# A change to a kernel

A Trainium2 kernel in raw Bass. Each change is traced through the code before it is run; then its result is given, and at the end why.

## The inputs

From the reference program:

~~~python
D_MODEL = 1024
BATCH = 1
SEQ = 1024
DEPTH = 1
DEC_BATCH = 8
DEC_SEQ = 8
PAST_LEN = 4096
PAGE_SIZE = 128
HEAD_DIM = 64
W_A = D_MODEL // 2
W_B = D_MODEL // 4
W_C = D_MODEL // 4
W_MIX = W_A + W_B + W_C
H_A = W_A // HEAD_DIM
KV_A = 2
REP_A = H_A // KV_A
Q_COLS = H_A * HEAD_DIM
KV_COLS = KV_A * HEAD_DIM
L_CMP = 32
SEL_BLOCK = 64
TOP_K = 16
N_LOCAL_FORCED = 2
FORCE_SCORE = 1.0e4
WINDOW = 512
WIN_QBLK = 128
SEL_QBLK = 64
CONV_B = 31
GN_GROUPS = 4
CONV_C = 4
LRU_BLOCKS = 4
LRU_BW = W_C // LRU_BLOCKS
LRU_C = 8.0
NUM_BUCKETS = 32
MAX_DISTANCE = 128
SM_SCALE = HEAD_DIM ** -0.5
EPS = 1e-6
NEG = -1e30
_SIZES = (Q_COLS, KV_COLS, KV_COLS, KV_COLS, KV_COLS, KV_COLS, KV_COLS, 3 * H_A, W_A, 2 * W_B, W_B, W_C, W_C)
D_IN = Q_COLS + 6 * KV_COLS + 3 * H_A + W_A + 3 * W_B + 2 * W_C
kernel_name = 'hymba_nsa_conformer_rglru_step'
~~~

The reference program's inputs, by name, type and shape:

~~~text
x_prompt: float32 [1, 1024, 1024]
x_sample: float32 [8, 8, 1024]
cache_cmp_k: float32 [1, 320, 128, 2, 64]
cache_cmp_v: float32 [1, 320, 128, 2, 64]
cache_sel_k: float32 [1, 320, 128, 2, 64]
cache_sel_v: float32 [1, 320, 128, 2, 64]
cache_win_k: float32 [1, 8, 512, 2, 64]
cache_win_v: float32 [1, 8, 512, 2, 64]
state_conv_b: float32 [1, 8, 30, 256]
state_conv_c: float32 [1, 8, 3, 256]
state_rglru: float32 [1, 8, 256]
page_table: int32 [8, 32]
rel_bias: float32 [32, 8]
g_pre: float32 [1, 1024]
g_post: float32 [1, 1024]
w_in: float32 [1, 1024, 3096]
w_out: float32 [1, 1024, 1024]
w_cmp_k: float32 [1, 32, 64]
w_cmp_v: float32 [1, 32, 64]
conv_b_w: float32 [1, 31, 256]
conv_b_b: float32 [1, 256]
gn_gain: float32 [1, 256]
gn_bias: float32 [1, 256]
w_pw_b: float32 [1, 256, 256]
conv_c_w: float32 [1, 4, 256]
conv_c_b: float32 [1, 256]
w_lru_a: float32 [1, 4, 64, 64]
b_lru_a: float32 [1, 256]
w_lru_x: float32 [1, 4, 64, 64]
b_lru_x: float32 [1, 256]
lru_lambda: float32 [1, 256]
~~~

## The kernel

This version passes the check below. Parts that the changes do not touch are left out, as marked.

~~~python
from contextlib import ExitStack
import numpy as np
import concourse.bass as bass
from concourse import mybir
F32 = mybir.dt.float32
I32 = mybir.dt.int32
ALU = mybir.AluOpType
ACT = mybir.ActivationFunctionType
X = mybir.AxisListType.X
P = 128
D = 1024
T = 1024
NB = 8
DS = 8
# ... lines 15 to 19 left out
G = 2
R = 4
# ... lines 22 to 38 left out
Q = S
# ... lines 40 to 118 left out
def decode_selectors():
    row = np.arange(P)
    b2, g, t, r = row // Q, row // 32 % G, row // R % DS, row % R
    o = np.zeros((P, 4, 3, P), np.float32)
    for pr in range(4):
        bgt = ((2 * pr + b2) * G + g) * DS + t
        o[bgt, pr, 0, row] = 1.0
        o[row, pr, 1, bgt] = 1.0
        o[(2 * pr + b2) * DS + t, pr, 2, row] = 1.0
    return o.reshape(P, -1)
def program(nc, dram, outs, scratch):
    with ExitStack() as ctx:
# ... lines 131 to 140 left out
        def main(name, n=None, off=0):
            a = at[name] + off
            return MAIN[:, a:a + (sizes[name] - off if n is None else n)]
# ... lines 144 to 435 left out
        def dve_tables(dve):
# ... lines 437 to 442 left out
            for t in range(DS):
                u = slice(t % 4 * BUCKETS, (t % 4 + 1) * BUCKETS)
                for b2 in range(2):
                    dve.tensor_copy(tok_tab[u, t // 4, b2 * Q:(b2 + 1) * Q].rearrange("p (g t r) -> p g t r", g=G, r=R)[:, :, t, :],
# ... lines 447 to 839 left out
        kd_ld = [sem(f"kd_ld{b}") for b in range(2)]
        vd_ld = [sem(n) for n in ("vd_ld_even", "vd_ld_odd", "vd_ld_second")]
# ... lines 842 to 875 left out
        def sp_natural(sp):
            wait_natural(sp)
            def whole(s, o, done):
                sp.dma_start(outs[o][0, 0].rearrange("(n p) g d -> p n (g d)", p=P), nat[:, s, 0:NT, :]).then_inc(done, 16)
                sp.dma_start(outs[o + 1][0].rearrange("b t g d -> (b t) (g d)"), nat[0:S, s, 8, :]).then_inc(done, 16)
            def local(s, o, done):
                sp.dma_start(outs[o][0, 0].rearrange("(n p) g d -> p n (g d)", p=P), nat[:, s, NT - WIN // P:NT, :]).then_inc(done, 16)
                sp.dma_start(outs[o + 1][0, :, WIN - DS:].rearrange("b t g d -> b t (g d)"), nat[0:S, s, 8, :]).then_inc(done, 16)
# ... lines 884 to 1007 left out
        def pe_decode_gates(pe):
# ... lines 1009 to 1011 left out
            for pr in range(4):
                last = pe.matmul(mail_bank(M_TG)[:, pr * 24:(pr + 1) * 24], sel(pr, 2)[0:S, :], gate_t[:, :], start=True, stop=True)
# ... lines 1014 to 1020 left out
        def sel(pr, k):
            return selectors[:, (pr * 3 + k) * P:(pr * 3 + k + 1) * P]
# ... lines 1023 to 1052 left out
        def pe_importance(pe):
            pe.wait_ge(SEM["dc_pair"], 1)
            bank_free(pe, M_IMP)
            for pr in range(4):
                last = pe.matmul(mail_bank(M_IMP)[:, 0:NBLK], sel(pr, 1), pair4[:, pr, :], start=(pr == 0), stop=(pr == 3))
# ... lines 1058 to 1060 left out
            for pr in range(4):
                last = pe.transpose(mail_bank(M_DPT)[:, pr * P:(pr + 1) * P], scd[:, pr, :], ident)
# ... lines 1063 to 1079 left out
        def pe_masks(pe):
            pe.wait_ge(SEM["topk_done"], 1)
            bank_free(pe, M_MASK)
            for pr in range(4):
                last = pe.matmul(mail_bank(M_MASK)[:, pr * NBLK:(pr + 1) * NBLK], sel(pr, 0), topk[:, 0:NBLK], start=True, stop=True)
# ... lines 1085 to 1155 left out
        for i in ORDER:
            for c in [None] + [PARTS[n][1] for n in range(FIRST_PART[i], LAST_PART[i] + 1)]:
                places = BY_VALUES if c is None else BY_TURN
                at_place = next(x for x in places if x > at_place and x[0] >= done_batch(i) + (c is not None))
                SIDE.append((at_place, i, "cmp" if c is None else "weight", c))
# ... lines 1161 to 1322 left out
        def pool_pairs(pool):
            pool.wait_ge(SEM["za_silu"], 2)
            pool_wide(pool, 0)
            for n, m in enumerate(WEIGHTS):
# ... lines 1327 to 1329 left out
                if n == len(WEIGHTS) - 1:
                    keys_used(pool, 0, 3)
                    pool_keys(pool, 1, 0)
# ... lines 1333 to 1361 left out
        def pe_pairs(pe):
# ... lines 1363 to 1384 left out
            def values(k):
                i, c, br, k0, nk_, kind, r0, heads = STEPS[k]
                n = PART_OF[k]
                if k == 0:
                    pe.wait_ge(SEM["cmp_pt"], 2)
                if k == PARTS[n][2]:
                    if n in SECOND:
                        pe.wait_ge(SEM["side_sb"], sum(x[0][0] <= B_OF[k] for x in SIDE))
                    else:
                        free = max((m for m in range(n) if m not in SECOND), default=-1)
                        pe.wait_ge(SEM["o_sb2"], free + 1) if free >= 0 else None
                for g in range(G):
                    pe.wait_ge(SEM["t_sb"], 2 * k + g + 1)
                for e in range(nk_):
                    for g in range(G):
                        p = probt[:, k % 2, g, 0:width(k)].rearrange("p (h e q) -> p h e q", h=heads, e=nk_)[:, :, e, :]
                        o = values_bank(n)[g * HD:(g + 1) * HD, r0 * P:(r0 + heads) * P].rearrange("p (h q) -> p h q", h=heads)
                        last = pe.matmul(o, nat[:, br, k0 + e, g * HD:(g + 1) * HD], p, start=(e == 0), stop=(e == nk_ - 1))
                last.then_inc(SEM["pv_ps"], 1)
            natural_free(pe, 6)
            scores(BATCH[0][0])
            for h in range(2):
                pe.wait_ge(taken[(M_VN + h) % 2], (M_VN + h) // 2 + 1)
            pe_prompt_turn(pe)
            scores(BATCH[0][1])
            pe.wait_ge(SEM["cmp_pt"], 1)
            for b in range(TAIL + 1):
                for j, k in enumerate(batch(b - 1)):
                    values(k)
                    for m, item in enumerate(SIDE):
                        if item[0] == (b, 0, j):
                            pe_side(pe, m)
                for j in range(2):
                    for k in batch(b)[j:j + 1]:
                        turn(k)
                    for m, item in enumerate(SIDE):
                        if item[0] == (b, 1, j) and b < TAIL:
                            pe_side(pe, m)
                if b == len(BATCH) - 1:
                    pe_decode_keys_turn(pe, 0, 0)
                for k in batch(b + 1):
                    scores(k)
        TAIL_SIDES = [m for m, item in enumerate(SIDE) if item[0][0] == TAIL]
        NC = PAST // 512
        ROUNDS = 5
        QUARTERS = [(b2, g, 32 * (2 * b2 + g)) for b2 in range(2) for g in range(G)]
        def k_no(r, c):
            return r * (NC + 1) + c
        def p_no(p, c):
            return p * (NC + 2) + c
        def p_par(p, c):
            return p * ((NC + 2) // 2) + c // 2
        SLOTS = [(0, 1), (2, 3), (4, 5), (6, 7), (NC,)]
        def keys_used(eng, r, c):
            eng.wait_ge(SEM["kt_ps"], 2 * (k_no(r, c) + 1))
        def values_used(eng, p, c):
            eng.wait_ge(dv[c % 2], p_par(p, c) + 1)
        def after(r, d):
            return (r, SLOTS[d + 1]) if d + 1 < len(SLOTS) else (r + 1, SLOTS[0])
        def swapped(c):
            return c < NC and c % 2 == 1
        def swapped_to(r, c):
            return r * NC // 2 + min(c + 1, NC) // 2
        def dve_swapped_queries(dve):
            for g in range(G):
                there, here = slice((1 - g) * HD, (2 - g) * HD), slice(g * HD, (g + 1) * HD)
                dve.tensor_copy(qbd[there, :, 32 * g:32 * (g + 1)], qbd[here, :, 32 * g:32 * (g + 1)])
            dve.drain().then_inc(SEM["q_swapped"], 1)
        KEYS, TURNED, SCORED = [2 * ((len(ROUND) + n) % 3) for n in range(3)]
        def keys_bank(r, c, b2, n=1):
            return bank((TURNED if r == 0 and swapped(c) else KEYS) + b2, n)
        def shared(r, c):
            return swapped(c) and k_no(r, c) <= k_no(1, 1)
        def keys_before(r, c):
            if r == 0:
                return (r, c - 2) if c >= 2 else None
            return (r, c - 1) if c else (r - 1, NC)
        def turned_bank(c):
            return bank(TURNED + c % 2)
        def scores_bank(r, c):
            return bank(SCORED + k_no(r, c) % 2)
        def gather(p):
            o = bank(6 + p % 2)
            return o[:, 0:HD], o[:, HD:2 * HD], o[:, 2 * HD:3 * HD], o[:, 3 * HD:3 * HD + P], o[:, 3 * HD + P:3 * HD + P + 2 * DS]
        EXPS = [(0, 512), (512, 1024), (1024, 2048), (2048, 3072), (3072, PAST + DS), (NEW_W, SN)]
# ... lines 1470 to 1485 stand in the diff
            pool.wait_ge(SEM["nat_ps"], 9)
            pool.wait_ge(SEM["kc_ready"], 1)
            pool.wait_ge(SEM["vnt_ready"], 1)
            pool_values(pool, 0, 0)
        def pool_first_keys(pool):
            pool.wait_ge(taken[M_MASK % 2], M_MASK // 2 + 1)
            pool.wait_ge(SEM["cmp_pt_ps"], 1)
            pool.wait_ge(so_out, 16 * N_SO)
            pool.wait_ge(k_compressed, 2)
# ... lines 1495 to 1520 stand in the diff
                    sp.dma_start(dst[:, b2, :], dram[src][2 * pr + b2].rearrange("(p j) c -> p (j c)", p=P)).then_inc(ld, 16)
            sp.wait_ge(SEM["s_max"], 2 * NS)
            window(0, "win_k", kw_d, kw_ld)
            window(0, "win_v", vw_d, vw_ld)
            for rnd in range(4):
                if rnd < 3:
                    keys_used(sp, rnd, NC)
                    window(rnd + 1, "win_k", kw_d, kw_ld)
                if rnd == 3:
                    for h in range(2):
                        keys_used(sp, 3, 4 * h + 3)
                        for k in (2 * h, 4 + 2 * h):
                            sp.dma_start(wo[:, k:k + 2, :], dram["w_out"][:, k:k + 2, :]).then_inc(ld_wo[h], 16)
                if rnd >= 1:
                    values_used(sp, rnd - 1, NC)
                    window(rnd, "win_v", vw_d, vw_ld)
        def turned(eng, p, c):
            eng.wait_ge(SEM["dp_ps"], p_no(p, c) + 1)
            n = p_par(p, c)
            if n >= 1:
                eng.wait_ge(dv[c % 2], n)
            rows, w = (P, 512) if c <= NC else (2 * DS, 2 * P)
            o, i = ptd2[0:rows, c % 2, 0:w], turned_bank(c)[0:rows, 0:w]
            (eng.activation(o, i, ACT.Copy) if c % 2 == 0 else eng.tensor_copy(o, i)).then_inc(dp_sb[c % 2], 1)
        def act_decode(act):
            def keys(r, c):
                k = k_no(r, c)
                for b2 in range(2):
                    act.wait_ge(SEM["kt_ps"], 2 * k + b2 + 1)
                    if b2 == 0 and k >= 4:
                        act.wait_ge(SEM["sd_ps"], k - 3)
                    o, i = ktc[:, k % 4, b2, :], keys_bank(r, c, b2)
                    if shared(r, c) and b2 == 1:
                        act.activation(o[HD:2 * HD], i[0:HD], ACT.Copy)
                    if swapped(c):
                        o, i = o[0:HD], i[HD:2 * HD]
                    act.activation(o, i, ACT.Copy).then_inc(SEM["kt_act"], 1)
            def exp(p, n):
                sm = sms[p % 2]
                a, b = EXPS[n]
                if n == 0:
                    act.wait_ge(SEM["mx_sel"], p + 1)
                if n == 5:
                    act.wait_ge(SEM["mx_win"], p + 1)
                act.activation(sd[:, a:b], sd[:, a:b], ACT.Exp, bias=sm[:, 40:41] if n < 5 else sm[:, 41:42],
                               accum_out=sm[:, 28 + n:29 + n] if n < 5 else sm[:, 43:44]).then_inc(SEM["ex_d"], 1)
            keys(0, 0)
            n = len(PARTS) - 1
            i, c = PARTS[n][0:2]
            act.wait_ge(SEM["pv_ps"], NS)
            act.wait_ge(SEM["oz"], ORDER.index(i) - 1)
            act.activation(oraw[:, i % 2, c, :], values_bank(n), ACT.Copy).then_inc(SEM["o_sb2"], 1)
            keys(0, 1)
            for rnd in range(ROUNDS):
                r, p = rnd, rnd - 1
                for d in range(len(SLOTS)):
                    r2, chunks = after(r, d)
                    if r2 < 4:
                        keys(r2, chunks[0])
                    if p == 0 and d == 0:
                        act.wait_ge(SEM["oz"], NT)
                    if p >= 0:
                        turned(act, p, 2 * d)
                    if p >= 0 and d < NC // 2:
                        exp(p, 2 + d)
                    if r2 < 4 and len(chunks) > 1:
                        keys(r2, chunks[1])
                    if r < 4 and d == NC // 2:
                        exp(r, 0)
                        exp(r, 1)
        def dve_decode(dve):
            near = dec_bias[:, NCB:NCB + L_CMP * NEAR].rearrange("p (j e) -> p j e", e=NEAR)
            new = dec_bias[:, NCB + L_CMP * NEAR:NCB + L_CMP * NEAR + DS]
            win = dec_bias[:, NBIAS - WIN:]
            def mask(r):
                dve.tensor_copy(mask2.rearrange("p (n k) -> p n k", k=2),
                                halves[:, r * NBLK:(r + 1) * NBLK].rearrange("p (n o) -> p n o", o=1).to_broadcast([P, NBLK, 2]))
                dve.drain()
            def peak(r, c):
                peaks = sms[r % 2][:, 16:16 + NC + 3]
# ... lines 1601 to 1653 left out
            def keys(r, c):
                k = k_no(r, c)
                dve.wait_ge(SEM["kt_ps"], 2 * k + 2)
                if k >= 4:
                    dve.wait_ge(SEM["sd_ps"], k - 3)
                n = 1 if shared(r, c) else 2
                dve.tensor_copy(ktc[HD:2 * HD, k % 4, 0:n].rearrange("p b n -> p (b n)"), keys_bank(r, c, 0, n)[0:HD]).then_inc(SEM["kt_dve"], 1)
# ... lines 1661 to 1663 left out
            keys(0, 1)
            dve_side(dve, rest.pop(0))
            for rnd in range(ROUNDS):
# ... lines 1667 to 1669 left out
                for d, mine in enumerate(SLOTS):
# ... lines 1671 to 1681 left out
                    if r2 < 4 and len(chunks) > 1:
                        keys(r2, chunks[1])
# ... lines 1684 to 1690 left out
        def pe_decode_keys_turn(pe, r, c):
            if c in (0, NC // 2, NC):
                pe.wait_ge(kw_ld if c == NC else kd_ld[c // (NC // 2)], 32 * r + 32)
            before = keys_before(r, c)
            for b2 in range(2):
                src = kd[:, b2, c * 512:(c + 1) * 512] if c < NC else kw_d[:, b2, :]
                if before is not None:
                    pe.wait_ge(SEM["kt_act"], 2 * k_no(*before) + b2 + 1)
                    if b2 == 0 and swapped(before[1]):
                        pe.wait_ge(SEM["kt_dve"], swapped_to(*before))
                for j in range(4):
                    last = pe.transpose(keys_bank(r, c, b2)[:, j * P:(j + 1) * P], src[:, j * P:(j + 1) * P], ident)
                last.then_inc(SEM["kt_ps"], 1)
        def pe_decode(pe):
            def new_scores(r):
# ... lines 1706 to 1708 left out
                for b2, g, q in QUARTERS:
                    rows = slice(g * HD, (g + 1) * HD)
                    last = pe.matmul(gather(r)[4][q:q + 32, :], qbd[rows, 2 * r + b2, 32 * g:32 * (g + 1)],
                                     proj[rows, KS:KW + 1, (2 * r + b2) * DS + T:(2 * r + b2 + 1) * DS + T], start=True, stop=True)
                last.then_inc(SEM["sn_ps"], 1)
            def scores(r, chunks):
# ... lines 1715 to 1721 left out
                for b2, g, q in QUARTERS:
                    for c in chunks:
                        at_ = (1 - g if swapped(c) else g) * HD
                        last = pe.matmul(scores_bank(r, c)[q:q + 32, :], qbd[at_:at_ + HD, 2 * r + b2, 32 * g:32 * (g + 1)],
                                         ktc[at_:at_ + HD, k_no(r, c) % 4, b2, :], start=True, stop=True)
                        if (b2, g) == (1, G - 1):
# ... lines 1728 to 1741 left out
            def blocks(p):
# ... lines 1743 to 1745 left out
                for b2, g, q in QUARTERS:
                    pe.matmul(gather(p)[2][q:q + 32, :], ptd[:, p * P + q:p * P + q + 32], vcn[:, 2 * p + b2, g * HD:(g + 1) * HD], start=True, stop=True)
            def values(p, c):
                pe.wait_ge(dp_sb[c % 2], p_par(p, c) + 1)
                if c in (0, NC // 2, NC):
                    pe.wait_ge(vw_ld, 32 * p + 32) if c == NC else values_loaded(pe, p, c // (NC // 2))
                if c <= NC:
                    for j in range(4):
                        for b2, g, q in QUARTERS:
                            at_ = (4 * c + j) * P % 2048
                            v = values_half(p, c // (NC // 2))[:, b2, at_:at_ + P] if c < NC else vw_d[:, b2, j * P:(j + 1) * P]
                            last = pe.matmul(gather(p)[0 if c < NC else 1][q:q + 32, :], ptd2[:, c % 2, j * P + q:j * P + q + 32], v[:, g * HD:(g + 1) * HD],
                                             start=(c in (0, NC) and j == 0), stop=False)
                    last.then_inc(dv[c % 2], 1)
            def new_values(p, k):
                c = NC + 1
                pe.wait_ge(dp_sb[c % 2], p_par(p, c) + 1)
                for b2, g, q in QUARTERS:
                    last = pe.matmul(gather(p)[k][q:q + 32, :], ptd2[0:2 * DS, c % 2, k * P + q:k * P + q + 32],
                                     vn[0:2 * DS, (2 * p + b2) * P + g * HD:(2 * p + b2) * P + (g + 1) * HD], start=False, stop=True)
# ... lines 1766 to 1775 left out
            for rnd in range(ROUNDS):
                r, p = rnd, rnd - 1
                for d, mine in enumerate(SLOTS):
# ... lines 1779 to 1797 left out
                    if p >= 0:
# ... lines 1799 to 1802 left out
                        for c in mine:
                            values(p, c)
# ... lines 1805 to 2185 left out
~~~

## The check

Each version is built for the chip and then run in the instruction-level simulator with its race detector on. The run must end, and the outputs must be finite and agree with the reference within bounds. A version can fail by a data race, a semaphore race, a deadlock, NaN or inf, wrong values, a read of memory that it has not written, or a refusal by the build. The simulator fills memory that was never written with NaN and refuses most reads of bytes that still belong to an earlier tile.

## Change 1, to the kernel above

~~~diff
--- before.py
+++ after.py
@@ -1470,16 +1470,26 @@
         EXP_OF = [1, 2, 3, 3, 4, 4, 5, 5, 6, 6]
         def half_rows(name):
             return dram[name].rearrange("n (h c) -> (n h) c", h=2)
-        def pool_keys(pool, pr, h):
+        def keys_landed(pr, h):
+            return kd_ld[h], 32 * pr
+        def values_landed(p, h):
+            return (vd_ld[2], 32 * p) if h else (vd_ld[p % 2], 32 * (p // 2))
+        def wait_gather(pool, ahead, b2):
+            if ahead is not None:
+                done, count = ahead
+                pool.wait_ge(done, count + 16 * (b2 + 1))
+        def pool_keys(pool, pr, h, ahead=None):
             for b2 in range(2):
+                wait_gather(pool, ahead, b2)
                 pool.indirect_dma_start(kd[:, b2, h * 2048:(h + 1) * 2048], None, half_rows("sel_k"),
                                         bass.IndirectOffsetOnAxis(row8[:, 2 * pr + b2, h:h + 1], 0)).then_inc(kd_ld[h], 16)
         def values_half(p, h):
             return vd[:, :, 2048:] if h else (vd_even if p % 2 == 0 else vd[:, :, 0:2048])
         def values_loaded(eng, p, h):
             eng.wait_ge(vd_ld[2], 32 * p + 32) if h else eng.wait_ge(vd_ld[p % 2], 32 * (p // 2) + 32)
-        def pool_values(pool, pr, h):
+        def pool_values(pool, pr, h, ahead=None):
             for b2 in range(2):
+                wait_gather(pool, ahead, b2)
                 pool.indirect_dma_start(values_half(pr, h)[:, b2, :], None, half_rows("sel_v"),
                                         bass.IndirectOffsetOnAxis(row8[:, 2 * pr + b2, h:h + 1], 0)).then_inc(vd_ld[2 if h else pr % 2], 16)
         def pool_first_values(pool):
@@ -1495,26 +1505,26 @@
             for h in range(2):
                 pool_keys(pool, 0, h)
         def pool_decode(pool):
-            def keys(pr, h):
+            def keys(pr, h, ahead):
                 keys_used(pool, pr - 1, 4 * h + 3)
-                pool_keys(pool, pr, h)
-            def values(pr, h):
+                pool_keys(pool, pr, h, ahead)
+            def values(pr, h, ahead):
                 before = pr - 1 if h else pr - 2
                 if before >= 0:
                     values_used(pool, before, 4 * h + 3)
-                pool_values(pool, pr, h)
-            keys(1, 1)
+                pool_values(pool, pr, h, ahead)
+            keys(1, 1, keys_landed(1, 0))
             pool.wait_ge(SEM["oz"], NT)
             for stored in nat_out:
                 pool.wait_ge(stored, 64)
-            values(0, 1)
-            values(1, 0)
+            values(0, 1, keys_landed(1, 1))
+            values(1, 0, values_landed(0, 1))
             for pr in (2, 3):
-                keys(pr, 0)
-                values(pr, 0)
-                keys(pr, 1)
-                values(pr - 1, 1)
-            values(3, 1)
+                keys(pr, 0, values_landed(1, 0) if pr == 2 else values_landed(1, 1))
+                values(pr, 0, keys_landed(pr, 0))
+                keys(pr, 1, values_landed(pr, 0))
+                values(pr - 1, 1, keys_landed(pr, 1))
+            values(3, 1, values_landed(2, 1))
         def sp_decode(sp):
             def window(pr, src, dst, ld):
                 for b2 in range(2):
~~~

### Trace

1. The hunks, in order.
 - Hunk 1a adds `keys_landed(pr, h)`, giving `(kd_ld[h], 32 * pr)`. It also adds `values_landed(p, h)`, giving `vd_ld[2]` with `32 * p`, or `vd_ld[p % 2]` with `32 * (p // 2)`.
 - Hunk 1b adds `wait_gather(pool, ahead, b2)`, a Pool wait for `count + 16 * (b2 + 1)`.
 - Hunk 1c puts that wait before each of the two gathers in `pool_keys` (buffer `kd`, semaphore `kd_ld[h]`).
 - Hunk 1d does the same in `pool_values` (buffers `vd`, `vd_even`; semaphores `vd_ld`).
 - Hunk 2 passes an `ahead` pair at every call in `pool_decode`. Call order, buffers, indices and old waits stay.

2. Names and operands. `kd_ld` has two entries and `vd_ld` three, so indices h in 0..1, p % 2 and 2 are in range. The calls outside `pool_decode` (`pool_keys(pool, 1, 0)`, `pool_values(pool, 0, 0)`, `pool_keys(pool, 0, h)`) pass no `ahead`, and `if ahead is not None` skips the wait there. No new memory is taken and no operand changes.

3. Do the new counts name the right gather? Each `pool_keys(pool, pr, h)` adds 16 twice to `kd_ld[h]`, so round pr moves it from 32·pr to 32·pr + 32. That agrees with the PE wait `32 * r + 32`. For values, the second half moves `vd_ld[2]` from 32·p to 32·p + 32, and the first half moves `vd_ld[p % 2]` from 32·(p // 2) upward. That agrees with `values_loaded`. The bases are correct.

4. Does any new wait ask for an increment that the Pool stream issues only later? By hand:
 - keys(1,1): `kd_ld[0]` 48, 64; source keys(1,0), issued in `pool_pairs`.
 - values(0,1): `kd_ld[1]` 48, 64; source keys(1,1), just issued.
 - values(1,0): `vd_ld[2]` 16, 32; source values(0,1).
 - pr = 2: keys(2,0) `vd_ld[1]` 16, 32; values(2,0) `kd_ld[0]` 80, 96; keys(2,1) `vd_ld[0]` 48, 64; values(1,1) `kd_ld[1]` 80, 96.
 - pr = 3: keys(3,0) `vd_ld[2]` 48, 64; values(3,0) `kd_ld[0]` 112, 128; keys(3,1) `vd_ld[1]` 48, 64; values(2,1) `kd_ld[1]` 112, 128.
 - Last: values(3,1) `vd_ld[2]` 80, 96; source values(2,1).
 Every source precedes its wait in Pool's own order, and a gather in flight needs nothing more from Pool's later stream. These waits close no cycle.

5. Can an earlier round's data be overwritten sooner? The old guards `keys_used(pool, pr - 1, 4 * h + 3)` and `values_used(pool, before, 4 * h + 3)` still stand before each call. The `oz` and `nat_out` waits also still stand before values(0,1). Added waits only delay the gathers, so no memory ordering is lost.

6. Are increments of two rounds on one semaphore ever mixed? For `kd_ld[0]`, round 1 is issued after `keys_used(pool, 0, 3)`. That count follows PE key turns, the first of which (c = 0) waited `kd_ld[0]` at 32. Round 0 had therefore fully landed and the value was exactly 32 before either round 1 gather started. Rounds 2 and 3 follow the same pattern. Across rounds the semaphores are clean.

7. Within a round, which increment meets the first wait? Take keys(1,1), b2 = 0: the wait is `kd_ld[0]` >= 32 + 16·1 = 48. Keys(1,0) issued two gathers through `pool_keys(pool, 1, 0)` without `ahead`, both with `.then_inc(kd_ld[h], 16)`. Nothing stands between the two gathers, and Pool passes both issues before it reaches keys(1,1). The value starts at 32 with two unordered +16 contributions pending. If b2 = 0 completes first, 48 comes from it; if b2 = 1 completes first, 48 comes from b2 = 1. On the chip, partial +1 posts of both can also sum to 16.

8. Might Pool's single queue order the two completions? The Trainium skill's page on DMA bandwidth and descriptors says two DMAs through the same engine are not ordered, and nothing orders DMAs across the 16 engines. It also describes this arithmetic for two in-flight DMAs that share one semaphore: a wait meant for the first can pass on the second's completions. Queue order does not close the question.

9. Do the new waits themselves serialise the pair elsewhere? In values(0,1), b2 = 0 is issued after `kd_ld[1]` >= 48 and b2 = 1 after `kd_ld[1]` >= 64. The second wait is on the key gathers and says nothing about the completion of values(0,1) b2 = 0. Both value gathers can then be in flight on `vd_ld[2]` when values(1,0) waits for 16. The same holds for 80 and 112 on `kd_ld` and for 16 and 48 on `vd_ld`. Every b2 = 0 wait before the one in values(3,1) is a midpoint wait over an unordered pair.

10. Did the earlier version contain such a wait on these semaphores? Its printed waits are `32 * r + 32`, `32 * p + 32` and `32 * (p // 2) + 32`, each the full sum of both gathers and so met only by all of them. The midpoint is new.

11. Does the midpoint wait guard data? After `kd_ld[0]` >= 48, Pool only starts a gather into another half of `kd`. PE still reads behind the full counts. Whichever gather satisfies it, values stay the same, so neither stale data nor wrong numbers follow. The b2 = 1 waits at full counts are unambiguous.

12. Weighing. No deadlock, memory race or illegal operand appears in the changed lines. The fault present on every schedule is the semaphore wait that either of two unordered gathers can meet, first at `kd_ld[0]` >= 48 in keys(1,1). It is harmless to values, but the race detector checks semaphores as well as data. The forecast is a semaphore race; the remaining doubt is whether the detector treats gathers of one Pool queue as completing in order.

Verdict before the run: it fails with a semaphore race (chance of passing: 20 in 100).

### Result

The version failed with a semaphore race.

~~~text
SemaphoreRace: Pool (I-590) waits for semaphore $235 kd_ld0 >= 48, which can be met by Pool (I-578) (incremented it to 48) and also by Pool (I-581) (incremented it to 64): on hardware the wait may pass after either.
~~~

## Trying a fix

Step 7 found this fault: Pool's wait `kd_ld0 >= 48` is keys(1,1) at `b2 = 0`, and I-578 and I-581 are the two unordered gathers of keys(1,0), whose sum is 64. Each `count + 16` wait of step 9, before the one in values(3,1), has the same slip. Only the pair's full count, `count + 32`, names a definite completion.

~~~diff
--- before.py
+++ after.py
@@ -1475,11 +1475,11 @@
         def values_landed(p, h):
             return (vd_ld[2], 32 * p) if h else (vd_ld[p % 2], 32 * (p // 2))
-        def wait_gather(pool, ahead, b2):
+        def wait_gather(pool, ahead):
             if ahead is not None:
                 done, count = ahead
-                pool.wait_ge(done, count + 16 * (b2 + 1))
+                pool.wait_ge(done, count + 32)
         def pool_keys(pool, pr, h, ahead=None):
+            wait_gather(pool, ahead)
             for b2 in range(2):
-                wait_gather(pool, ahead, b2)
                 pool.indirect_dma_start(kd[:, b2, h * 2048:(h + 1) * 2048], None, half_rows("sel_k"),
                                         bass.IndirectOffsetOnAxis(row8[:, 2 * pr + b2, h:h + 1], 0)).then_inc(kd_ld[h], 16)
@@ -1489,6 +1489,6 @@
             eng.wait_ge(vd_ld[2], 32 * p + 32) if h else eng.wait_ge(vd_ld[p % 2], 32 * (p // 2) + 32)
         def pool_values(pool, pr, h, ahead=None):
+            wait_gather(pool, ahead)
             for b2 in range(2):
-                wait_gather(pool, ahead, b2)
                 pool.indirect_dma_start(values_half(pr, h)[:, b2, :], None, half_rows("sel_v"),
                                         bass.IndirectOffsetOnAxis(row8[:, 2 * pr + b2, h:h + 1], 0)).then_inc(vd_ld[2 if h else pr % 2], 16)
~~~

Every new wait now needs both gathers of the named pair, so neither alone can meet it. The next round's increments on that semaphore are issued after the wait. Both sources are already in Pool's past, so no cycle closes. At most one pair named by these calls is in flight, as the change intended. Buffers and old guards are untouched; the small remaining risk is a second fault hidden behind the first. Chance of passing: 93 in 100.

The patched version passed the check.

The pass confirms that the full-count waits clear the semaphore race; the patched version was not run on a chip. The patch cures the fault. It gives up the overlap between one call's second gather and the next call's first, so "as the change intended" is too strong: the change allowed that overlap. Also, "whose sum is 64" is inexact: the two gathers add 32 to a base of 32.

## Why change 1 failed

When a wait counts DMA increments, one that may be in flight and that it does not count is safe only if it is ordered after the wait or after the increments counted. The simulator's race detector applies this, and of the two gathers of keys(1,0), whichever is left uncounted at 48 meets neither condition: both are issued before the wait, and neither waits for the other. Before the change Pool had no such wait, and the printed waits took full sums. By the code a chip would get the same values, since the midpoint only paces Pool.

The trace in hindsight. The forecast of a semaphore race was right. Steps 7 and 8 decided it: an unordered pair with a wait at its midpoint, and no help from queue order. Step 10 showed that the printed older waits use full sums. The counts in step 4 recompute correctly from `keys_landed` and `values_landed`. The result settles step 12's doubt: the detector does not take two gathers of one Pool queue as completing in order. The other midpoint waits in step 9 are not named by the message; the patched version has none of them.

To carry over. When a change adds a wait on a semaphore that several DMAs increment, list the increments that may be in flight at that moment. A count that takes in only some of them is safe only if the others are ordered after the wait or after those counted. Being issued on one queue does not give that order, and the rule holds even when the wait only paces issue.
